# A change to a kernel

A Trainium2 kernel in Tile for eight cores. Each change is traced through the code before it is run; then its result is given, and at the end why.

## The inputs

From the reference program:

~~~python
D_MODEL = 1024
BATCH = 1
SEQ = 256
DEPTH = 1
HEAD_DIM = 64
N_HEADS_A = 8
N_KV_A = 2
GROUP_A = N_HEADS_A // N_KV_A
N_HEADS_B = 8
WINDOW = 128
WIN_BLOCK = 128
T5_BUCKETS = 32
T5_MAX_DIST = 128
GRID_W = 64
NA_ROWS = 8
NA_COLS = 16
PEER_HEADS = 8
PEER_KEYS = 128
N_EXPERTS = PEER_KEYS * PEER_KEYS
PEER_QDIM = 256
PEER_HALF = PEER_QDIM // 2
PEER_TOPK = 16
PEER_CHUNK = 128
EPS = 1e-6
NEG = -1e30
W_QA = N_HEADS_A * HEAD_DIM
W_KVA = N_KV_A * HEAD_DIM
W_B = N_HEADS_B * HEAD_DIM
D_MIX = W_QA + W_B
D_IN = W_QA + 2 * W_KVA + 3 * W_B
IN_SPLITS = [W_QA, W_QA + W_KVA, W_QA + 2 * W_KVA, W_QA + 2 * W_KVA + W_B, W_QA + 2 * W_KVA + 2 * W_B]
kernel_name = "hymba_window_natten_peer_block"
_drawn_inputs = setup_float32
def setup_float32(seed: int = 0) -> dict:
    key = jax.random.key(0)
    ks = jax.random.split(key, 20)
    f32 = jnp.float32
    D = D_MODEL
    nrm = lambda k, shape, s: jax.random.normal(k, shape, f32) * s
    return {
        "x": nrm(ks[0], (BATCH, SEQ, D), 1.0),
        "c": nrm(ks[1], (BATCH, D), 1.0),
        "w_ada": nrm(ks[2], (DEPTH, D, 6 * D), 0.5 * D ** -0.5),
        "b_ada": nrm(ks[3], (DEPTH, 6 * D), 0.02),
        "norm1_g": 1.0 + nrm(ks[4], (DEPTH, D), 0.02),
        "w_in": nrm(ks[5], (DEPTH, D, D_IN), D ** -0.5),
        "sink_a": nrm(ks[6], (DEPTH, N_HEADS_A), 0.5),
        "t5_table": nrm(ks[7], (T5_BUCKETS, N_HEADS_A), 0.3),
        "rpb_b": nrm(ks[8], (DEPTH, N_HEADS_B, 2 * NA_ROWS - 1, 2 * NA_COLS - 1), 0.3),
        "out_norm_a": 1.0 + nrm(ks[9], (DEPTH, W_QA), 0.02),
        "out_norm_b": 1.0 + nrm(ks[10], (DEPTH, W_B), 0.02),
        "w_out": nrm(ks[11], (DEPTH, D_MIX, D), D_MIX ** -0.5),
        "norm2_g": 1.0 + nrm(ks[12], (DEPTH, D), 0.02),
        "w_query": nrm(ks[13], (DEPTH, D, PEER_HEADS * PEER_QDIM), D ** -0.5),
        "sub_keys": nrm(ks[14], (DEPTH, PEER_HEADS, 2, PEER_KEYS, PEER_HALF), PEER_HALF ** -0.5),
        "u_experts": nrm(ks[15], (DEPTH, N_EXPERTS, D), D ** -0.5),
        "v_experts": nrm(ks[16], (DEPTH, N_EXPERTS, D), 1.0),
        "final_g": 1.0 + nrm(ks[17], (D,), 0.02),
    }
def setup_float32(seed=0):
    import zlib
    import numpy as np
    out = dict(_drawn_inputs(seed))
    spreads = {}
    factors = {'norm1_g': 4.043,
     'sink_a': 8.0,
     'out_norm_a': 57.817,
     'out_norm_b': 56.133,
     'final_g': 25.518,
     'norm2_g': 15.888}
    for name, (base, spread) in spreads.items():
        noise = np.random.default_rng([zlib.crc32(name.encode()), seed]).standard_normal(out[name].shape)
        drawn = base * np.exp(spread * noise) if base else spread * noise
        out[name] = __import__('jax').numpy.asarray(drawn.astype(out[name].dtype))
    for name, factor in factors.items():
        out[name] = (out[name] * factor).astype(out[name].dtype)
    return out
def setup_inputs():
    return {k: jnp.asarray(v).astype(jnp.bfloat16) for k, v in setup_float32(0).items()}
~~~

## The kernel

This version passes the check below.

~~~python
import math
import numpy as np
import ml_dtypes
import concourse.bass as bass
from concourse import mybir
from concourse.masks import make_identity
F32 = mybir.dt.float32
F32R = mybir.dt.float32r
BF = mybir.dt.bfloat16
I32 = mybir.dt.int32
AF = mybir.ActivationFunctionType
OP = mybir.AluOpType
AX = mybir.AxisListType
EPS = 1e-6
NEG = -1e30
SHARD = ("core_a", "core_b", "hbm")
GROUPS = [list(range(8))]
def input_shard_spec():
    return {
        "c": (None, SHARD),
        "w_ada": (None, SHARD, None),
        "w_query": (None, None, SHARD),
        "sub_keys": (None, SHARD, None, None, None),
        "u_experts": (None, SHARD, None),
        "v_experts": (None, SHARD, None),
        "t5_table": (None, SHARD),
        "sink_a": (None, SHARD),
        "rpb_b": (None, SHARD, None, None),
    }
def t5_onehot():
    rel = np.arange(-255, 256)
    n = np.abs(rel)
    nf = np.maximum(n, 1).astype(np.float32)
    large = 8 + (np.log(nf / np.float32(8)) / np.float32(math.log(16.0)) * np.float32(8)).astype(np.int32)
    large = np.minimum(large, 15)
    bucket = np.where(rel > 0, 16, 0) + np.where(n < 8, n, large)
    oh = np.zeros((33, 511), np.float32)
    oh[bucket, np.arange(511)] = 8.0
    oh[:32, n > 128] = 0.0
    oh[32, n > 128] = 1.0
    return oh.astype(ml_dtypes.bfloat16)
def window_mask():
    cq = np.arange(64)
    st = np.clip(cq - 8, 0, 48)
    ck = np.arange(64)
    ok = (ck[None] >= st[:, None]) & (ck[None] < st[:, None] + 16)
    m = np.where(ok, 0.0, NEG)
    return np.tile(m, (2, 4)).astype(ml_dtypes.bfloat16)
def const_b():
    blk = np.kron(np.eye(2), np.ones((64, 64)))
    iota = np.tile(np.arange(128), (128, 1))
    sel = np.zeros((128, 2, 32))
    for r in range(8):
        for i in range(16):
            for c in range(2):
                sel[r * 16 + i, c, c * 16 + i] = 1.0
    same_t = np.kron(np.ones((8, 8)), np.eye(16))
    rs8 = np.zeros((128, 128))
    for base in (0, 64):
        rs8[base:base + 8] = np.kron(np.eye(8), np.ones((1, 16)))
    parts = [blk, iota, sel.reshape(128, 64), same_t, rs8]
    return np.concatenate(parts, 1).astype(ml_dtypes.bfloat16)
def kernel(tc, ins, outs):
    nc = tc.nc
    out = outs[0]
    ET = mybir.EngineType
    PE, ACT, DVE, POOL, SP = nc.tensor, nc.scalar, nc.vector, nc.gpsimd, nc.sync
    def dep(later, earlier):
        tc.add_manual_dep(later.ins, earlier.ins.name,
                          mybir.DependencyInfo(mybir.DependencyClass.Sync, mybir.DependencyReason.DATA), reason="pace")
    def bc(ap, axis, n):
        a = ap.unsqueeze(axis)
        shp = list(a.shape)
        shp[axis] = n
        return a.to_broadcast(shp)
    def exchange(dst, src, **kw):
        with tc.collective(replica_groups=GROUPS, shared_outs=[dst], sems=1) as cc:
            (recv,) = cc.sems
            inc = cc.remote_dma_broadcast_einops(dst, src, remote_sem=recv, **kw)
            cc.wait_inc(recv, inc, acquire=[dst])
    with tc.sbuf_pool(name="sb", bufs=1) as sb, tc.psum_pool(name="pm", bufs=1) as pm, \
            tc.tile_pool(name="dr", bufs=1, space=bass.MemoryType.DRAM) as dr, \
            tc.manual_schedule(engines={ET.PE, ET.Activation, ET.DVE, ET.SP}):
        early_cm = tc.sbuf_pool(name="early", bufs=1)
        early = early_cm.__enter__()
        late = None
        def t(name, shape, dt=F32):
            return sb.tile(shape, dt, name=name)
        def te(name, shape, dt=F32):
            return early.tile(shape, dt, name=name)
        def tl(name, shape, dt=F32):
            return late.tile(shape, dt, name=name)
        def ps(bank, shape, dt=F32):
            return pm.tile(shape, dt, name=f"bank{bank}", tag=f"bank{bank}", bufs=1)
        c_sb = t("c_sb", [128, 1], BF)
        ACT.dma_start(out=c_sb[:], in_=ins["c"][:, :].rearrange("a p -> p a"))
        t5c = t("t5c", [32, 1], BF)
        ACT.dma_start(out=t5c[:], in_=ins["t5_table"][:, :])
        ACT.preload_act_table_set("natural_log_exp_and_others")
        x_sb = te("x_sb", [128, 2, 1024], BF)
        for u in range(2):
            SP.dma_start(out=x_sb[:, u], in_=ins["x"][0, u * 128:(u + 1) * 128, :])
        wadaA = te("wadaA", [128, 2048], BF)
        SP.dma_start(out=wadaA[:], in_=ins["w_ada"][0, :, 0:2048])
        oh_d = nc.inline_tensor(t5_onehot(), name="t5oh")
        oh = te("oh", [33, 511], BF)
        ACT.dma_start(out=oh[:], in_=oh_d[:, :])
        wz = t("wz", [128, 640], BF)
        DVE.memset(wz[:], 0.0)
        E = te("E", [64, 7, 127], BF)
        DVE.memset(E[:], 0.0)
        rp = te("rp", [64, 7, 31], BF)
        ACT.dma_start(out=rp[:], in_=ins["rpb_b"][0, :, 4:11, :].to_broadcast([64, 7, 31]))
        wm_d = nc.inline_tensor(window_mask(), name="wm_c")
        wmask = te("wmask", [128, 256], BF)
        vecs = t("vecs", [80, 128], BF)
        POOL.dma_start(out=vecs[0:48, :], in_=ins["b_ada"][0].rearrange("(a b) -> a b", b=128))
        POOL.dma_start(out=vecs[48:56, :], in_=ins["norm1_g"][0].rearrange("(a b) -> a b", b=128))
        ident_t = t("ident", [128, 128], BF)
        make_identity(nc, ident_t[:])
        ident = ident_t[:]
        sinkb = t("sinkb", [128, 1], BF)
        POOL.dma_start(out=sinkb[:], in_=ins["sink_a"][0:1, 0:1].to_broadcast([128, 1]))
        POOL.dma_start(out=wmask[:], in_=wm_d[:, :])
        vecs2 = t("vecs2", [96, 128], BF)
        pid = SP.partition_id()
        kv = pid // 4
        win = te("win", [128, 6, 8, 64], BF)
        W = ins["w_in"][0]
        def load_win(g, base, off):
            return SP.dma_start(out=win[:, g], in_=W[:, base:base + 512 if base in (0, 768, 1280, 1792) else base + 128]
                                .rearrange("(k p) n -> p k n", p=128)[:, :, bass.ds(off, 64)])
        load_win(1, 512, kv * 64)
        warm_ps = ps(7, [128, 512])
        def warm(n):
            for _ in range(n):
                PE.matmul(warm_ps[:], wz[:, 0:128], wz[:, 128:640], start=True, stop=True, skip_group_check=True)
        warm(8)
        t5w = te("t5w", [33, 128], BF)
        DVE.memset(t5w[:], NEG)
        eps = t("eps", [128, 1])
        DVE.memset(eps[:], EPS)
        ones_t = t("ones", [128, 128], BF)
        DVE.memset(ones_t[:], 1.0)
        ones = ones_t[:]
        class Ada:
            def __init__(self, name, w, n, bank, pa=None):
                self.n, self.name = n, name
                self.pa = ps(bank, [128, n, 2])[:] if pa is None else pa
                for m in range(n):
                    PE.matmul(self.pa[:, m, :], w[:, m * 128:(m + 1) * 128], chl[:], start=True, stop=True, skip_group_check=True)
            def send(self):
                self.a1 = t(self.name + "1", [128, self.n])
                self.sent = DVE.tensor_reduce(out=self.a1[:], in_=self.pa, axis=AX.X, op=OP.add)
                self.a8 = t(self.name + "8", [128, 8, self.n])
                exchange(self.a8[:], self.a1[:], repeat="R p f -> S p R f")
                return self
            def reduce(self):
                red = t(self.name + "r", [128, self.n])
                DVE.tensor_reduce(out=red[:], in_=self.a8[:].rearrange("p r n -> p n r"), axis=AX.X, op=OP.add)
                return red
        ss = t("ss", [128, 2, 2])
        sm = t("sm", [128, 2])
        rstd = t("rstd", [128, 2])
        junk = te("junk", [128, 512], BF)
        junk3 = te("junk3", [128, 512], BF)
        xT = [ps(b, [128, 2, 256]) for b in range(4)]
        dhl = {}
        t5s = te("t5s", [128, 511], BF)
        d5 = dr.tile([128 * 511 + 512], BF, name="d5")
        dE = dr.tile([64 * 889 + 1024], BF, name="dE")
        def sqx(u):
            ACT.activation(junk[:], x_sb[:, u, 0:512], AF.Square, accum_out=ss[:, u, 0:1])
            DVE.scalar_tensor_tensor(out=junk3[:], in0=x_sb[:, u, 512:1024], scalar=1.0, in1=x_sb[:, u, 512:1024], op0=OP.mult, op1=OP.mult,
                                     accum_out=ss[:, u, 1:2])
        def sumx(u):
            DVE.tensor_add(sm[:, u:u + 1], ss[:, u, 0:1], ss[:, u, 1:2])
            ACT.activation(rstd[:, u:u + 1], sm[:, u:u + 1], AF.Ln, scale=1.0 / 1024, bias=eps[:])
            ACT.activation(rstd[:, u:u + 1], rstd[:, u:u + 1], AF.Exp, scale=-0.5)
        def diag(u):
            dh = te(f"dh{u}", [128, 128], BF)
            dl = te(f"dl{u}", [128, 128], BF)
            DVE.tensor_scalar(out=dh[:], in0=ident, scalar1=rstd[:, u:u + 1], scalar2=None, op0=OP.mult)
            DVE.scalar_tensor_tensor(out=dl[:], in0=ident, scalar=rstd[:, u:u + 1], in1=dh[:], op0=OP.mult, op1=OP.subtract)
            dhl[u] = dh, dl
        def transpose_x(u):
            dh, dl = dhl[u]
            for k in range(8):
                o = xT[k // 2][:, k % 2, u * 128:(u + 1) * 128]
                PE.matmul(o, x_sb[:, u, k * 128:(k + 1) * 128], dh[:], start=True, stop=False)
                PE.matmul(o, x_sb[:, u, k * 128:(k + 1) * 128], dl[:], start=False, stop=True)
        pt5 = ps(5, [128, 511])
        ce = t("ce", [128, 1])
        cf1 = t("cf1", [128, 1])
        chl = t("chl", [128, 2], BF)
        DVE.tensor_scalar(out=ce[:], in0=c_sb[:], scalar1=-1.0, scalar2=80.0, op0=OP.mult, op1=OP.min)
        DVE.tensor_copy(cf1[:], c_sb[:])
        sqx(0)
        ACT.activation(ce[:], ce[:], AF.Exp)
        sumx(0)
        DVE.tensor_scalar(out=ce[:], in0=ce[:], scalar1=1.0, scalar2=None, op0=OP.add)
        DVE.reciprocal(ce[:], ce[:])
        DVE.tensor_scalar(out=chl[:, 0:1], in0=cf1[:], scalar1=ce[:], scalar2=None, op0=OP.mult)
        DVE.scalar_tensor_tensor(out=chl[:, 1:2], in0=cf1[:], scalar=ce[:], in1=chl[:, 0:1], op0=OP.mult, op1=OP.subtract)
        DVE.tensor_copy(t5w[0:32, :], t5c[:].to_broadcast([32, 128]))
        sqx(1)
        diag(0)
        load_win(0, 0, pid * 64)
        load_win(2, 768, pid * 64)
        load_win(3, 1280, pid * 64)
        adaA = Ada("adaA", wadaA, 16, 4)
        PE.matmul(pt5[:], t5w[:], oh[:], start=True, stop=True)
        ACT.copy(t5s[:], pt5[:])
        sumx(1)
        adaA.send()
        DVE.tensor_scalar(out=E[:, :, 48:79], in0=rp[:], scalar1=8.0, scalar2=None, op0=OP.mult)
        SP.dma_start(out=dE[0:64 * 889].rearrange("(p f) -> p f", f=889), in_=E[:].rearrange("p a b -> p (a b)"))
        SP.dma_start(out=d5[0:128 * 511].rearrange("(p f) -> p f", f=511), in_=t5s[:])
        diag(1)
        transpose_x(0)
        transpose_x(1)
        pv = ps(6, [128, 56], BF)
        PE.transpose(pv[:], vecs[0:56, :], ident[0:56, 0:56])
        vT = t("vT", [128, 56])
        DVE.tensor_copy(vT[:], pv[:])
        warm(4)
        iot = []
        lab_n = t("lab_n", [128, 256], I32)
        iot.append(POOL.iota(lab_n[:], [[0, 2], [1, 128]], base=0, channel_multiplier=0))
        lab_c = t("lab_c", [128, 70], I32)
        iot.append(POOL.iota(lab_c[:, 0:32], [[16, 2], [1, 16]], base=0, channel_multiplier=0))
        iot.append(POOL.iota(lab_c[:, 32:62], [[16, 6], [1, 5]], base=32, channel_multiplier=0))
        iot.append(POOL.iota(lab_c[:, 62:70], [[16, 8]], base=128, channel_multiplier=0))
        load_win(4, 640, kv * 64)
        load_win(5, 1792, pid * 64)
        cb_d = nc.inline_tensor(const_b(), name="cb_c")
        cb = t("cb", [128, 576], BF)
        SP.dma_start(out=cb[:], in_=cb_d[:, :])
        xo = te("xo", [32, 1024], BF)
        for v in range(2):
            SP.dma_start(out=xo[16 * v:16 * v + 16, :], in_=ins["x"][0, bass.ds(pid * 16 + 128 * v, 16), :])
        SP.dma_start(out=vecs2[0:8, :], in_=ins["norm2_g"][0].rearrange("(a b) -> a b", b=128))
        SP.dma_start(out=vecs2[8:16, 0:64], in_=ins["out_norm_a"][0].rearrange("(a b) -> a b", b=64))
        SP.dma_start(out=vecs2[8:16, 64:128], in_=ins["out_norm_b"][0].rearrange("(a b) -> a b", b=64))
        SP.dma_start(out=vecs2[64:72, :], in_=ins["final_g"].rearrange("(a b) -> a b", b=128))
        bbx = te("bbx", [128, 2, 508], BF)
        bax = te("bax", [128, 2, 256], BF)
        d5v = d5[127:127 + 128 * 510].rearrange("(p f) -> p f", f=510)
        SP.dma_start(out=bax[:], in_=bass.AP(tensor=d5v.tensor, offset=d5v.offset, ap=[[510, 128], [128, 2], [1, 256]]))
        ba = [bax[:, 1 - u, :] for u in range(2)]
        for r2 in range(2):
            o = (1 - r2) * 127 + 63
            dEv = dE[o:o + 64 * 888].rearrange("(p f) -> p f", f=888)
            SP.dma_start(out=bbx[r2 * 64:r2 * 64 + 64],
                         in_=bass.AP(tensor=dEv.tensor, offset=dEv.offset, ap=[[888, 64], [254, 2], [1, 508]]))
        wadaB = te("wadaB", [128, 3072], BF)
        SP.dma_start(out=wadaB[:, 0:1536], in_=ins["w_ada"][0, :, 2048:3584])
        SP.dma_start(out=wadaB[:, 1536:3072], in_=ins["w_ada"][0, :, 3584:5120])
        blk, iota, sel = cb[:, 0:128], cb[:, 128:256], cb[:, 256:320]
        chain = []
        def paced(i, d=3):
            chain.append(i)
            if len(chain) > d:
                dep(chain[-1], chain[-1 - d])
            return i
        wout = te("wout", [128, 8, 1024], BF)
        wo_src = ins["w_out"][0].rearrange("(h r p) n -> h p r n", h=2, p=64)
        for c4 in range(4):
            for h in range(2):
                cs = slice(c4 * 256, (c4 + 1) * 256)
                paced(SP.dma_start(out=wout[h * 64:(h + 1) * 64, :, cs], in_=wo_src[h][:, :, cs]), 4)
        U = [sb.tile([128, 1024], BF, name=f"U{i}", tag="UV", bufs=20) for i in range(16)]
        V = [sb.tile([128, 1024], BF, name=f"V{i}", tag="UV", bufs=20) for i in range(16)]
        def load_u(i, d):
            return paced(SP.dma_start(out=U[i][:], in_=ins["u_experts"][0, i * 128:(i + 1) * 128, :]), d)
        for i in range(2):
            load_u(i, 4)
        wq = t("wq", [128, 8, 256], BF)
        wq_src = ins["w_query"][0].rearrange("(k p) n -> p k n", p=128)
        for h in range(2):
            paced(SP.dma_start(out=wq[:, 4 * h:4 * h + 4], in_=wq_src[:, 4 * h:4 * h + 4]), 4)
        sk = t("sk", [128, 2, 128], BF)
        paced(SP.dma_start(out=sk[:], in_=ins["sub_keys"][0, 0].rearrange("s n c -> n s c")), 4)
        load_u(2, 4)
        load_u(3, 3)
        wadaC = t("wadaC", [128, 1024], BF)
        held = [load_u(4, 3)]
        for i in range(5, 16):
            load_u(i, 3)
        paced(SP.dma_start(out=wadaC[:], in_=ins["w_ada"][0, :, 5120:6144]))
        for i in range(16):
            paced(SP.dma_start(out=V[i][:], in_=ins["v_experts"][0, i * 128:(i + 1) * 128, :]))
        winr = te("winr", [128, 8, 384], F32R)
        def cast(g, eng):
            dst = (0, 2, 1, 3, 4, 5)[g]
            return (eng.copy if eng is ACT else eng.tensor_copy)(winr[:, :, dst * 64:(dst + 1) * 64], win[:, g])
        cast(1, POOL)
        casts = [cast(0, POOL), cast(2, POOL)]
        sink8 = te("sink8", [128, 1], BF)
        DVE.tensor_scalar(out=sink8[:], in0=sinkb[:], scalar1=8.0, scalar2=None, op0=OP.mult)
        adaT = t("adaT", [128, 6, 8])
        adaf = adaT[:].rearrange("p g k -> p (g k)")
        sh1, sc1, ga1, sh2, sc2, ga2 = (adaT[:, g, :] for g in range(6))
        redA = adaA.reduce()
        DVE.tensor_add(adaf[:, 0:16], redA[:], vT[:, 0:16])
        G1 = t("G1", [128, 8])
        DVE.scalar_tensor_tensor(out=G1[:], in0=sc1, scalar=1.0, in1=vT[:, 48:56], op0=OP.add, op1=OP.mult)
        hT = te("hT", [128, 8, 256], F32R)
        korder = (0, 2, 1, 3, 4, 6, 5, 7)
        for k in range(8):
            src = xT[k // 2][:, k % 2, :]
            if (k // 2) % 2 == 0:
                ACT.activation(hT[:, k, :], src, AF.Identity, scale=G1[:, k:k + 1], bias=sh1[:, k:k + 1])
            else:
                DVE.tensor_scalar(out=hT[:, k, :], in0=src, scalar1=G1[:, k:k + 1], scalar2=sh1[:, k:k + 1], op0=OP.mult, op1=OP.add)
        casts += [cast(3, POOL), cast(4, POOL), cast(5, POOL)]
        for c_ in casts:
            dep(c_, adaA.sent)
        pq = ps(5, [128, 256])
        warm(2)
        pkk = ps(6, [128, 256])
        p4 = ps(4, [128, 512])
        pvv = p4[:, 0:256].rearrange("p (u d) -> p u d", u=2)
        for j, k in enumerate(korder):
            PE.matmul(pq[:], winr[:, k, 0:128], hT[:, k, :], start=(j == 0), stop=(j == 7))
            PE.matmul(pkk[:], winr[:, k, 128:256], hT[:, k, :], start=(j == 0), stop=(j == 7))
        qT = te("qT", [128, 256], F32R)
        kT = te("kT", [128, 256], F32R)
        bb = te("bb", [128, 2, 256], BF)
        ACT.copy(qT[:], pq[:])
        DVE.tensor_copy(kT[:], pkk[:])
        for u in range(2):
            DVE.tensor_tensor(out=bb[:, u, :].rearrange("p (r c) -> p r c", c=64), in0=bbx[:, 1 - u, :].rearrange("p (r c) -> p r c", c=127)[:, :, 0:64],
                              in1=wmask[:].rearrange("p (r c) -> p r c", c=64), op=OP.add)
        def vproj(u):
            for j, k in enumerate(korder):
                PE.matmul(pvv[:, u, :], hT[:, k, u * 128:(u + 1) * 128], winr[:, k, 256:384], start=(j == 0), stop=(j == 7))
        order = [(u, X) for X in (0, 1) for u in range(2)]
        sps = {}
        for n, (u, X) in enumerate(order):
            sps[X, u] = ps(n, [128, 257 if X == 0 else 256])
        for X in range(2):
            for u in range(2):
                s = sps[X, u]
                bias = ba[u] if X == 0 else bb[:, u, :]
                if X == 0:
                    PE.matmul(s[:, 256:257], ident, sink8[:], start=True, stop=False, skip_group_check=True)
                PE.matmul(s[:, 0:256], ident, bias, start=(X == 1), stop=False, skip_group_check=True)
            for u in range(2):
                PE.matmul(sps[X, u][:, 0:256], qT[X * 64:X * 64 + 64, u * 128:(u + 1) * 128], kT[X * 64:X * 64 + 64, :],
                          start=False, stop=True, skip_group_check=True)
        vproj(0)
        vproj(1)
        adaB = Ada("adaB", wadaB, 24, None, p4[:, 256:304].rearrange("p (n c) -> p n c", c=2))
        v_sb = t("v_sb", [128, 2, 128], BF)
        zs, pfs, pbs = {}, {}, {}
        def soft_a(u, X):
            mx = t(f"mx{X}{u}", [128, 1])
            DVE.reduce_max(mx[:], sps[X, u][:], axis=AX.X)
            DVE.tensor_scalar(out=mx[:], in0=mx[:], scalar1=-0.125, scalar2=None, op0=OP.mult)
            W_ = 257 if X == 0 else 256
            p = te(f"p{X}{u}", [128, 257])
            z = t(f"z{X}{u}", [128, 1])
            ACT.activation(p[:, 0:W_], sps[X, u][:], AF.Exp, bias=mx[:], scale=0.125, accum_out=z[:])
            zs[X, u], pfs[X, u] = z, p
        pT = [ps(6, [128, 2, 256], BF), ps(5, [128, 2, 256], BF)]
        def soft_b(u, X):
            z, p = zs[X, u], pfs[X, u]
            DVE.reciprocal(z[:], z[:])
            pb = te(f"pb{X}{u}", [128, 256], BF)
            DVE.tensor_scalar(out=pb[:], in0=p[:, 0:256], scalar1=z[:], scalar2=None, op0=OP.mult)
            for kc in range(2):
                PE.transpose(pT[X][:, kc, u * 128:(u + 1) * 128], pb[:, kc * 128:(kc + 1) * 128], ident)
        pTs = [te(f"pTs{X}", [128, 2, 256], BF) for X in range(2)]
        soft_a(0, 0)
        soft_a(1, 0)
        soft_a(0, 1)
        soft_a(1, 1)
        adaB.send()
        soft_b(0, 0)
        warm(1)
        soft_b(1, 0)
        warm(1)
        soft_b(0, 1)
        soft_b(1, 1)
        ACT.copy(v_sb[:], pvv)
        ACT.copy(pTs[0][:], pT[0][:])
        po = ps(0, [128, 256])
        DVE.tensor_copy(pTs[1][:], pT[1][:])
        for X in range(2):
            for kc in range(2):
                PE.matmul(po[X * 64:X * 64 + 64, :], v_sb[:, kc, X * 64:X * 64 + 64], pTs[X][:, kc, :], start=(kc == 0), stop=(kc == 1))
        oT = t("oT", [128, 8, 32], BF)
        DVE.tensor_copy(oT[:].rearrange("p s (u i) -> p u s i", u=2), po[:].rearrange("p (u s i) -> p u s i", u=2, i=16))
        mT = t("mT", [128, 8, 32], BF)
        exchange(mT[:], oT[:], rearrange="R p S f -> S p R f")
        pv2 = ps(5, [128, 16], BF)
        PE.transpose(pv2[:], vecs2[0:16, :], ident[0:16, 0:16])
        vT2 = t("vT2", [128, 16])
        DVE.tensor_copy(vT2[:], pv2[:])
        onorm = vT2[:, 8:16]
        pxo = ps(2, [128, 8, 32], BF)
        for k in range(8):
            PE.transpose(pxo[:, k, :], xo[:, k * 128:(k + 1) * 128], ident[0:32, 0:32])
        prf = ps(6, [128, 128])
        PE.matmul(prf[:], cb[64:72, 448:576], vecs2[64:72, :], start=True, stop=True)
        fgn = t("fgn", [128, 128])
        samet = t("samet", [128, 128])
        onesr = t("onesr", [128, 128], F32R)
        xoT = t("xoT", [128, 8, 32])
        ACT.copy(xoT[:], pxo[:])
        identf_t = t("identf", [128, 128])
        ACT.copy(identf_t[:], ident)
        identf = identf_t[:]
        ACT.copy(fgn[:], prf[:])
        NPRE = 4
        UT = t("UT", [128, 16, 8, 128], BF)
        gz = t("gz", [128, 16, 2, 128], BF)
        def ut(n, eng):
            pu = ps((7, 0, 1, 3)[n] if n < NPRE else (3, 7)[n % 2], [128, 8, 128], BF)
            for k in range(8):
                PE.transpose(pu[:, k, :], U[n][:, k * 128:(k + 1) * 128], ident)
            if eng is None:
                return pu
            (ACT.copy if eng is ACT else DVE.tensor_copy)(UT[:, n], pu[:])
        warm(3)
        sq = t("sq", [128, 8, 32], BF)
        DVE.tensor_mul(sq[:], mT[:], mT[:])
        mo = t("mo", [128, 8, 32])
        DVE.tensor_mul(mo[:], mT[:], bc(onorm, 2, 32))
        pss = ps(3, [128, 32])
        for r in range(8):
            PE.matmul(pss[:], blk, sq[:, r, :], start=(r == 0), stop=(r == 7))
        rn = t("rn", [128, 32])
        ACT.activation(rn[:], pss[:], AF.Ln, scale=1.0 / 512, bias=eps[:])
        ACT.activation(rn[:], rn[:], AF.Exp, scale=-0.5)
        mx_ = t("mixed", [128, 8, 32], BF)
        DVE.tensor_mul(mx_[:], mo[:], bc(rn[:], 1, 8))
        px1 = [ps(4, [128, 4, 32]), ps(5, [128, 4, 32])]
        for dk in range(8):
            for r in range(8):
                PE.matmul(px1[dk // 4][:, dk % 4, :], wout[:, r, dk * 128:(dk + 1) * 128], mx_[:, r, :], start=(r == 0), stop=(r == 7))
        redB = adaB.reduce()
        DVE.tensor_add(adaf[:, 16:40], redB[:], vT[:, 16:40])
        G2 = t("G2", [128, 8])
        DVE.scalar_tensor_tensor(out=G2[:], in0=sc2, scalar=1.0, in1=vT2[:, 0:8], op0=OP.add, op1=OP.mult)
        x1 = t("x1", [128, 8, 32])
        sq2 = t("sq2", [128, 8, 32], BF)
        hg = t("hg", [128, 8, 32])
        ps2 = ps(6, [128, 32])
        hv = [slice(0, 4), slice(4, 8)]
        for h in hv:
            DVE.tensor_mul(x1[:, h], px1[h.start // 4][:], bc(ga1[:, h], 2, 32))
            DVE.tensor_add(x1[:, h], x1[:, h], xoT[:, h])
            ACT.activation(sq2[:, h], x1[:, h], AF.Square)
        pu1 = ut(0, None)
        for r in range(8):
            PE.matmul(ps2[:], ones, sq2[:, r, :], start=(r == 0), stop=(r == 7))
        DVE.tensor_mul(hg[:], x1[:], bc(G2[:], 2, 32))
        rn2 = t("rn2", [128, 32])
        ACT.activation(rn2[:], ps2[:], AF.Ln, scale=1.0 / 1024, bias=eps[:])
        ACT.activation(rn2[:], rn2[:], AF.Exp, scale=-0.5)
        ACT.copy(UT[:, 0], pu1[:])
        DVE.tensor_mul(hg[:], hg[:], bc(rn2[:], 1, 8))
        h2 = t("h2", [128, 8, 32], BF)
        for h_ in held:
            dep(h_, DVE.tensor_add(h2[:], hg[:], bc(sh2, 2, 32)))
        h2a = t("h2a", [128, 8, 8, 32], BF)
        exchange(h2a[:], h2[:], repeat="R p k t -> S p R k t")
        def h2u(k):
            return h2a[:, :, k, :].rearrange("p r (u i) -> p u r i", u=2)
        early_cm.__exit__(None, None, None)
        late_cm = tc.sbuf_pool(name="late", bufs=1, reuse_waits="tile")
        late = late_cm.__enter__()
        def zz_(n2):
            pz = ps(n2 % 2, [128, 2, 256])
            for nn in range(2):
                for k in range(8):
                    PE.matmul(pz[:, nn, :], UT[:, 2 * n2 + nn, k, :], h2u(k), start=(k == 0), stop=(k == 7))
            ACT.activation(gz[:, 2 * n2:2 * n2 + 2].rearrange("p n u t -> p (n u t)"), pz[:].rearrange("p n t -> p (n t)"), AF.Gelu_apprx_tanh)
        pk = ps(6, [128, 2, 128], BF)
        for s in range(2):
            PE.transpose(pk[:, s, :], sk[:, s, :], ident)
        kTs = t("kTs", [128, 2, 128], F32R)
        DVE.tensor_copy(kTs[:], pk[:])
        ut(1, DVE)
        ut(2, ACT)
        ut(3, DVE)
        ACT.preload_act_table_set("gelu_apprx_tanh_and_others")
        pqq = [ps(5, [128, 2, 128]), ps(6, [128, 2, 128])]
        sc_ps = [ps(4, [128, 256]), ps(2, [128, 256])]
        qs = [t(f"qs{u}", [128, 2, 128], F32R) for u in range(2)]
        def qmm(u, s):
            for k in range(8):
                PE.matmul(pqq[u][:, s, :], wq[:, k, s * 128:(s + 1) * 128], h2a[:, :, k, u * 16:(u + 1) * 16], start=(k == 0), stop=(k == 7))
        def smm(u):
            for s in range(2):
                PE.matmul(sc_ps[u][:, s * 128:(s + 1) * 128], qs[u][:, s, :], kTs[:, s, :], start=True, stop=True)
        qmm(0, 0)
        qmm(0, 1)
        DVE.tensor_copy(qs[0][:], pqq[0][:])
        qmm(1, 0)
        smm(0)
        qmm(1, 1)
        ACT.copy(qs[1][:], pqq[1][:])
        iotaX = t("iotaX", [128, 128, 16], BF)
        POOL.tensor_copy(iotaX[:], bc(iota, 2, 16))
        Ls, Os, Grs = {}, {}, {}
        tk = {}
        def topk_a(u):
            se = t(f"se{u}", [128, 256])
            DVE.scalar_tensor_tensor(out=se[:].bitcast(I32), in0=sc_ps[u][:].bitcast(I32), scalar=-128, in1=lab_n[:],
                                     op0=OP.bitwise_and, op1=OP.bitwise_or)
            vv = t(f"vv{u}", [128, 2, 16])
            row = [se[:, s * 128:(s + 1) * 128] for s in range(2)]
            for s in range(2):
                DVE.max(out=vv[:, s, 0:8], in_=row[s])
            for s in range(2):
                DVE.match_replace(out=row[s], in_to_replace=vv[:, s, 0:8], in_values=row[s], imm_value=-3.0e38)
            for s in range(2):
                DVE.max(out=vv[:, s, 8:16], in_=row[s])
            cd = t(f"cd{u}", [128, 70])
            a, b = vv[:, 0, :], vv[:, 1, :]
            DVE.tensor_tensor(out=cd[:, 0:32].rearrange("p (i j) -> p i j", i=2), in0=bc(a[:, 0:2], 2, 16), in1=bc(b, 1, 2), op=OP.add)
            DVE.tensor_tensor(out=cd[:, 32:62].rearrange("p (i j) -> p i j", i=6), in0=bc(a[:, 2:8], 2, 5), in1=bc(b[:, 0:5], 1, 6), op=OP.add)
            DVE.tensor_tensor(out=cd[:, 62:70], in0=a[:, 8:16], in1=b[:, 0:1].to_broadcast([128, 8]), op=OP.add)
            iv = t(f"iv{u}", [128, 2, 16], I32)
            DVE.tensor_scalar(out=iv[:], in0=vv[:].bitcast(I32), scalar1=127, scalar2=None, op0=OP.bitwise_and)
            DVE.scalar_tensor_tensor(out=cd[:].bitcast(I32), in0=cd[:].bitcast(I32), scalar=-256, in1=lab_c[:],
                                     op0=OP.bitwise_and, op1=OP.bitwise_or)
            ivb = t(f"ivb{u}", [128, 2, 16], BF)
            POOL.tensor_copy(ivb[:], iv[:])
            vk = t(f"vk{u}", [128, 16])
            DVE.max(out=vk[:, 0:8], in_=cd[:])
            DVE.match_replace(out=cd[:], in_to_replace=vk[:, 0:8], in_values=cd[:], imm_value=-3.0e38)
            nm = t(f"nm{u}", [128, 1])
            DVE.tensor_scalar(out=nm[:], in0=vk[:, 0:1], scalar1=-0.5, scalar2=None, op0=OP.mult)
            DVE.max(out=vk[:, 8:16], in_=cd[:])
            tk[u] = vk, nm, vv, ivb
        def topk_t(u):
            vk, nm, vv, ivb = tk[u]
            th = t(f"th{u}", [128, 16])
            ACT.activation(th[:], vk[:], AF.Tanh, bias=nm[:], scale=0.5)
            tk[u] = vk, nm, vv, ivb, th
        def topk_b(u):
            vk, nm, vv, ivb, th = tk[u]
            ij = t(f"ij{u}", [128, 2, 16], I32)
            DVE.tensor_scalar(out=ij[:, 0, :], in0=vk[:].bitcast(I32), scalar1=255, scalar2=4, op0=OP.bitwise_and, op1=OP.logical_shift_right)
            DVE.tensor_scalar(out=ij[:, 1, :], in0=vk[:].bitcast(I32), scalar1=15, scalar2=None, op0=OP.bitwise_and)
            ijb = t(f"ijb{u}", [128, 2, 16], BF)
            DVE.tensor_copy(ijb[:], ij[:])
            L = t(f"L{u}", [128, 48], BF)
            eq = t(f"eq{u}", [128, 2, 16, 16], BF)
            lab_i = iota[:, 0:16]
            for s in range(2):
                DVE.tensor_tensor(out=eq[:, s], in0=bc(ijb[:, s, :], 2, 16), in1=bc(lab_i, 1, 16), op=OP.is_equal)
            for s in range(2):
                DVE.tensor_tensor(out=eq[:, s], in0=eq[:, s], in1=bc(ivb[:, s, :], 1, 16), op=OP.mult)
            with nc.allow_low_precision("integers below 128 are exact in bf16"):
                DVE.tensor_reduce(out=L[:, 0:32].rearrange("p (s k) -> p s k", s=2), in_=eq[:], axis=AX.X, op=OP.add)
            dn = t(f"dn{u}", [128, 16])
            DVE.tensor_scalar(out=dn[:], in0=th[:], scalar1=-1.0, scalar2=1.0, op0=OP.mult, op1=OP.add)
            DVE.reciprocal(dn[:], dn[:])
            zz = t(f"zz{u}", [128, 1])
            ex = t(f"ex{u}", [128, 16])
            DVE.scalar_tensor_tensor(out=ex[:], in0=th[:], scalar=1.0, in1=dn[:], op0=OP.add, op1=OP.mult, accum_out=zz[:])
            DVE.reciprocal(zz[:], zz[:])
            DVE.tensor_scalar(out=L[:, 32:48], in0=ex[:], scalar1=zz[:], scalar2=None, op0=OP.mult)
            Lr = t(f"Lr{u}", [16, 3, 8, 16], BF)
            exchange(Lr[:], L[:].rearrange("p (q k) -> p q k", q=3), rearrange="R (S i) q k -> S i q R k")
            Ls[u] = Lr
        def lists_a(u):
            pl = ps(4, [128, 48], BF)
            for qn in range(3):
                PE.transpose(pl[:, qn * 16:(qn + 1) * 16], Ls[u][:, qn].rearrange("i r k -> i (r k)"), ident[0:16, 0:16])
            tk[u] = pl
        def lists_b(u):
            scs = t(f"scs{u}", [128, 48], BF)
            DVE.tensor_copy(scs[:], tk[u][:])
            O1 = Os[u, 1] = tl(f"O1{u}", [128, 128, 16], BF)
            O2 = Os[u, 2] = tl(f"O2{u}", [128, 128, 16], BF)
            DVE.tensor_tensor(out=O2[:], in0=iotaX[:], in1=bc(scs[:, 16:32], 1, 128), op=OP.is_equal)
            DVE.tensor_tensor(out=O2[:], in0=O2[:], in1=bc(scs[:, 32:48], 1, 128), op=OP.mult)
            DVE.tensor_tensor(out=O1[:], in0=iotaX[:], in1=bc(scs[:, 0:16], 1, 128), op=OP.is_equal)
        def gates(u):
            O1, O2 = Os[u, 1], Os[u, 2]
            Gs = tl(f"Gs{u}", [128, 8, 16, 16], BF)
            gview = Gs[:].rearrange("p s n i -> p i (s n)")
            for q4 in range(4):
                pG = ps((5, 6, 2, 4)[q4], [128, 4, 128])
                for ii in range(4):
                    i = q4 * 4 + ii
                    PE.matmul(pG[:, ii, :], O2[:, :, i], O1[:, :, i], start=True, stop=True)
                ACT.copy(gview[:, q4 * 4:q4 * 4 + 4, :], pG[:])
            Gr = tl(f"Gr{u}", [128, 8, 16, 16], BF)
            exchange(Gr[:], Gs[:], rearrange="R p S n i -> S p R n i")
            Grs[u] = Gr
        def uts(*ns):
            for n in ns:
                ut(n, ACT)
        x1p = t("x1p", [128, 2, 8, 16])
        g2d = tl("g2d", [128, 8, 128], F32R)
        g2b = tl("g2b", [128, 1024])
        uts(4, 5)
        zz_(0)
        smm(1)
        topk_a(0)
        topk_t(0)
        topk_b(0)
        uts(6, 7)
        zz_(1)
        topk_a(1)
        uts(8, 9)
        zz_(2)
        topk_t(1)
        topk_b(1)
        adaC = Ada("adaC", wadaC, 8, 2).send()
        uts(10, 11)
        zz_(3)
        lists_a(0)
        uts(12, 13)
        lists_b(0)
        zz_(4)
        uts(14, 15)
        lists_a(1)
        redC = adaC.reduce()
        DVE.tensor_add(adaf[:, 40:48], redC[:], vT[:, 40:48])
        zz_(5)
        gates(0)
        lists_b(1)
        ACT.copy(onesr[:], ones)
        ACT.copy(samet[:], cb[:, 320:448])
        zz_(6)
        DVE.tensor_tensor(out=g2d[:], in0=bc(identf, 1, 8), in1=bc(ga2, 2, 128), op=OP.mult)
        DVE.tensor_copy(x1p[:], x1[:].rearrange("p k (u i) -> p u k i", u=2))
        gates(1)
        zz_(7)
        for h in range(2):
            pgb = ps((4, 6)[h], [128, 512])
            PE.matmul(pgb[:], onesr[:], g2d[:, 4 * h:4 * h + 4].rearrange("p k c -> p (k c)"), start=True, stop=True)
            ACT.copy(g2b[:, h * 512:(h + 1) * 512], pgb[:])
        ACT.preload_act_table_set("natural_log_exp_and_others")
        AT = [tl(f"AT{u}", [128, 16, 8, 16], BF) for u in range(2)]
        py = [[ps(3, [128, 512]), ps(7, [128, 512])], [ps(0, [128, 512])]]
        pyq = [ps(1, [128, 256]), ps(6, [128, 256])]
        yr = []
        def mix(u, n0):
            DVE.tensor_tensor(out=AT[u][:, n0:n0 + 4], in0=gz[:, n0:n0 + 4, u, :].rearrange("p n (r i) -> p n r i", r=8),
                              in1=Grs[u][:, :, n0:n0 + 4, :].rearrange("p r n i -> p n r i"), op=OP.mult)
        def ymm(u, n0, halves=(0, 1)):
            for dh_ in halves:
                for n in range(n0, n0 + 4):
                    PE.matmul(py[u][dh_][:], AT[u][:, n].rearrange("p r i -> p (r i)"), V[n][:, dh_ * 512:(dh_ + 1) * 512],
                              start=(n == 0), stop=(n == 15))
        def ymq(q, n0):
            for n in range(n0, n0 + 4):
                PE.matmul(pyq[q][:], AT[1][:, n].rearrange("p r i -> p (r i)"), V[n][:, 512 + q * 256:768 + q * 256],
                          start=(n == 0), stop=(n == 15))
        ysb = [tl(f"ysb{u}", [128, 1024], BF) for u in range(2)]
        def evac(u, h):
            cs = slice(h * 512, (h + 1) * 512)
            DVE.tensor_mul(ysb[u][:, cs], py[u][h][:], g2b[:, cs])
        def send(u):
            yrr = tl(f"yrr{u}", [128, 1024], BF)
            exchange(yrr[:], ysb[u][:], rearrange="R (S i) f -> S (R i) f")
            yr.append(yrr)
        pyr = {}
        def tail_x(u):
            pyr[u] = ps((2, 4)[u], [128, 128])
            for g in range(4):
                PE.matmul(pyr[u][32 * g:32 * g + 32, :], x1p[:, u, 2 * g:2 * g + 2, :].rearrange("p c i -> p (c i)"), identf,
                          start=True, stop=False, skip_group_check=True)
        def tail_a(u):
            for g in range(4):
                for c in range(2):
                    PE.matmul(pyr[u][32 * g:32 * g + 32, :], sel[:, c * 32:(c + 1) * 32], yr[u][:, (2 * g + c) * 128:(2 * g + c + 1) * 128],
                              start=False, stop=(c == 1), skip_group_check=True)
            s3 = t(f"s3{u}", [128, 1])
            junk2 = tl(f"junk2{u}", [128, 128])
            ACT.activation(junk2[:], pyr[u][:], AF.Square, accum_out=s3[:])
            tk["s3", u] = s3
        def tail_b(u):
            p3 = ps(5, [128, 1])
            PE.matmul(p3[:], samet[:], tk["s3", u][:], start=True, stop=True)
            r3 = t(f"r3{u}", [128, 1])
            ACT.activation(r3[:], p3[:], AF.Ln, scale=1.0 / 1024, bias=eps[:])
            ACT.activation(r3[:], r3[:], AF.Exp, scale=-0.5)
            on = tl(f"on{u}", [128, 128], BF)
            DVE.scalar_tensor_tensor(out=on[:], in0=pyr[u][:], scalar=r3[:], in1=fgn[:], op0=OP.mult, op1=OP.mult)
            oa = tl(f"oa{u}", [128, 8, 128], BF)
            exchange(oa[:], on[:], repeat="R (k i) f -> S (R i) k f", sizes={"k": 8})
            SP.dma_start(out=out[0, u * 128:(u + 1) * 128, :], in_=oa[:].rearrange("p k f -> p (k f)"))
        for n4 in range(4):
            mix(0, 4 * n4)
        for n4 in range(4):
            ymm(0, 4 * n4)
        for n4 in range(4):
            mix(1, 4 * n4)
        evac(0, 0)
        evac(0, 1)
        send(0)
        tail_x(0)
        ymm(1, 0, (0,))
        ymm(1, 4, (0,))
        for q in range(2):
            ymq(q, 0)
        tail_a(0)
        for q in range(2):
            ymq(q, 4)
        tail_b(0)
        for q in range(2):
            ymq(q, 8)
        ymm(1, 8, (0,))
        ymm(1, 12, (0,))
        evac(1, 0)
        for q in range(2):
            ymq(q, 12)
            DVE.tensor_mul(ysb[1][:, 512 + q * 256:768 + q * 256], pyq[q][:], g2b[:, 512 + q * 256:768 + q * 256])
        send(1)
        tail_x(1)
        tail_a(1)
        tail_b(1)
        late_cm.__exit__(None, None, None)
~~~

## The check

Each version is built for the chip and then run in the instruction-level simulator with its race detector on. The run must end, and the outputs must be finite and agree with the reference within bounds. A version can fail by a data race, a semaphore race, a deadlock, NaN or inf, wrong values, a read of memory that it has not written, or a refusal by the build. The simulator fills memory that was never written with NaN and refuses most reads of bytes that still belong to an earlier tile. Tile gives a tile its slot at its first write; tiles of one tag take their slots in the order in which the code first writes them, while other ready work may be reordered; a deadlock over slots is found when the kernel is built.

## Change 1, to the kernel above

~~~diff
--- before.py
+++ after.py
@@ -207,22 +207,24 @@
         diag(0)
         load_win(0, 0, pid * 64)
         load_win(2, 768, pid * 64)
-        load_win(3, 1280, pid * 64)
         adaA = Ada("adaA", wadaA, 16, 4)
         PE.matmul(pt5[:], t5w[:], oh[:], start=True, stop=True)
+        pv = ps(6, [128, 56], BF)
+        PE.transpose(pv[:], vecs[0:56, :], ident[0:56, 0:56])
+        vT = t("vT", [128, 56])
         ACT.copy(t5s[:], pt5[:])
         sumx(1)
         adaA.send()
+        dep(load_win(3, 1280, pid * 64), adaA.sent)
         DVE.tensor_scalar(out=E[:, :, 48:79], in0=rp[:], scalar1=8.0, scalar2=None, op0=OP.mult)
         SP.dma_start(out=dE[0:64 * 889].rearrange("(p f) -> p f", f=889), in_=E[:].rearrange("p a b -> p (a b)"))
         SP.dma_start(out=d5[0:128 * 511].rearrange("(p f) -> p f", f=511), in_=t5s[:])
         diag(1)
+        DVE.tensor_copy(vT[:], pv[:])
+        sink8 = te("sink8", [128, 1], BF)
+        DVE.tensor_scalar(out=sink8[:], in0=sinkb[:], scalar1=8.0, scalar2=None, op0=OP.mult)
         transpose_x(0)
         transpose_x(1)
-        pv = ps(6, [128, 56], BF)
-        PE.transpose(pv[:], vecs[0:56, :], ident[0:56, 0:56])
-        vT = t("vT", [128, 56])
-        DVE.tensor_copy(vT[:], pv[:])
         warm(4)
         iot = []
         lab_n = t("lab_n", [128, 256], I32)
@@ -235,14 +237,6 @@
         load_win(5, 1792, pid * 64)
         cb_d = nc.inline_tensor(const_b(), name="cb_c")
         cb = t("cb", [128, 576], BF)
-        SP.dma_start(out=cb[:], in_=cb_d[:, :])
-        xo = te("xo", [32, 1024], BF)
-        for v in range(2):
-            SP.dma_start(out=xo[16 * v:16 * v + 16, :], in_=ins["x"][0, bass.ds(pid * 16 + 128 * v, 16), :])
-        SP.dma_start(out=vecs2[0:8, :], in_=ins["norm2_g"][0].rearrange("(a b) -> a b", b=128))
-        SP.dma_start(out=vecs2[8:16, 0:64], in_=ins["out_norm_a"][0].rearrange("(a b) -> a b", b=64))
-        SP.dma_start(out=vecs2[8:16, 64:128], in_=ins["out_norm_b"][0].rearrange("(a b) -> a b", b=64))
-        SP.dma_start(out=vecs2[64:72, :], in_=ins["final_g"].rearrange("(a b) -> a b", b=128))
         bbx = te("bbx", [128, 2, 508], BF)
         bax = te("bax", [128, 2, 256], BF)
         d5v = d5[127:127 + 128 * 510].rearrange("(p f) -> p f", f=510)
@@ -256,6 +250,14 @@
         wadaB = te("wadaB", [128, 3072], BF)
         SP.dma_start(out=wadaB[:, 0:1536], in_=ins["w_ada"][0, :, 2048:3584])
         SP.dma_start(out=wadaB[:, 1536:3072], in_=ins["w_ada"][0, :, 3584:5120])
+        SP.dma_start(out=cb[:], in_=cb_d[:, :])
+        xo = te("xo", [32, 1024], BF)
+        for v in range(2):
+            SP.dma_start(out=xo[16 * v:16 * v + 16, :], in_=ins["x"][0, bass.ds(pid * 16 + 128 * v, 16), :])
+        SP.dma_start(out=vecs2[0:8, :], in_=ins["norm2_g"][0].rearrange("(a b) -> a b", b=128))
+        SP.dma_start(out=vecs2[8:16, 0:64], in_=ins["out_norm_a"][0].rearrange("(a b) -> a b", b=64))
+        SP.dma_start(out=vecs2[8:16, 64:128], in_=ins["out_norm_b"][0].rearrange("(a b) -> a b", b=64))
+        SP.dma_start(out=vecs2[64:72, :], in_=ins["final_g"].rearrange("(a b) -> a b", b=128))
         blk, iota, sel = cb[:, 0:128], cb[:, 128:256], cb[:, 256:320]
         chain = []
         def paced(i, d=3):
@@ -268,24 +270,24 @@
         for c4 in range(4):
             for h in range(2):
                 cs = slice(c4 * 256, (c4 + 1) * 256)
-                paced(SP.dma_start(out=wout[h * 64:(h + 1) * 64, :, cs], in_=wo_src[h][:, :, cs]), 4)
+                paced(SP.dma_start(out=wout[h * 64:(h + 1) * 64, :, cs], in_=wo_src[h][:, :, cs]), 4 if c4 < 2 else 3)
         U = [sb.tile([128, 1024], BF, name=f"U{i}", tag="UV", bufs=20) for i in range(16)]
         V = [sb.tile([128, 1024], BF, name=f"V{i}", tag="UV", bufs=20) for i in range(16)]
         def load_u(i, d):
             return paced(SP.dma_start(out=U[i][:], in_=ins["u_experts"][0, i * 128:(i + 1) * 128, :]), d)
         for i in range(2):
-            load_u(i, 4)
+            load_u(i, 3)
         wq = t("wq", [128, 8, 256], BF)
         wq_src = ins["w_query"][0].rearrange("(k p) n -> p k n", p=128)
         for h in range(2):
-            paced(SP.dma_start(out=wq[:, 4 * h:4 * h + 4], in_=wq_src[:, 4 * h:4 * h + 4]), 4)
+            paced(SP.dma_start(out=wq[:, 4 * h:4 * h + 4], in_=wq_src[:, 4 * h:4 * h + 4]), 3)
         sk = t("sk", [128, 2, 128], BF)
-        paced(SP.dma_start(out=sk[:], in_=ins["sub_keys"][0, 0].rearrange("s n c -> n s c")), 4)
-        load_u(2, 4)
-        load_u(3, 3)
+        paced(SP.dma_start(out=sk[:], in_=ins["sub_keys"][0, 0].rearrange("s n c -> n s c")), 3)
+        for i in range(2, 5):
+            load_u(i, 3)
         wadaC = t("wadaC", [128, 1024], BF)
-        held = [load_u(4, 3)]
-        for i in range(5, 16):
+        held = [load_u(5, 3)]
+        for i in range(6, 16):
             load_u(i, 3)
         paced(SP.dma_start(out=wadaC[:], in_=ins["w_ada"][0, :, 5120:6144]))
         for i in range(16):
@@ -296,8 +298,6 @@
             return (eng.copy if eng is ACT else eng.tensor_copy)(winr[:, :, dst * 64:(dst + 1) * 64], win[:, g])
         cast(1, POOL)
         casts = [cast(0, POOL), cast(2, POOL)]
-        sink8 = te("sink8", [128, 1], BF)
-        DVE.tensor_scalar(out=sink8[:], in0=sinkb[:], scalar1=8.0, scalar2=None, op0=OP.mult)
         adaT = t("adaT", [128, 6, 8])
         adaf = adaT[:].rearrange("p g k -> p (g k)")
         sh1, sc1, ga1, sh2, sc2, ga2 = (adaT[:, g, :] for g in range(6))
@@ -329,9 +329,6 @@
         bb = te("bb", [128, 2, 256], BF)
         ACT.copy(qT[:], pq[:])
         DVE.tensor_copy(kT[:], pkk[:])
-        for u in range(2):
-            DVE.tensor_tensor(out=bb[:, u, :].rearrange("p (r c) -> p r c", c=64), in0=bbx[:, 1 - u, :].rearrange("p (r c) -> p r c", c=127)[:, :, 0:64],
-                              in1=wmask[:].rearrange("p (r c) -> p r c", c=64), op=OP.add)
         def vproj(u):
             for j, k in enumerate(korder):
                 PE.matmul(pvv[:, u, :], hT[:, k, u * 128:(u + 1) * 128], winr[:, k, 256:384], start=(j == 0), stop=(j == 7))
@@ -339,7 +336,7 @@
         sps = {}
         for n, (u, X) in enumerate(order):
             sps[X, u] = ps(n, [128, 257 if X == 0 else 256])
-        for X in range(2):
+        def scores(X):
             for u in range(2):
                 s = sps[X, u]
                 bias = ba[u] if X == 0 else bb[:, u, :]
@@ -349,9 +346,9 @@
             for u in range(2):
                 PE.matmul(sps[X, u][:, 0:256], qT[X * 64:X * 64 + 64, u * 128:(u + 1) * 128], kT[X * 64:X * 64 + 64, :],
                           start=False, stop=True, skip_group_check=True)
+        scores(0)
         vproj(0)
         vproj(1)
-        adaB = Ada("adaB", wadaB, 24, None, p4[:, 256:304].rearrange("p (n c) -> p n c", c=2))
         v_sb = t("v_sb", [128, 2, 128], BF)
         zs, pfs, pbs = {}, {}, {}
         def soft_a(u, X):
@@ -374,6 +371,11 @@
         pTs = [te(f"pTs{X}", [128, 2, 256], BF) for X in range(2)]
         soft_a(0, 0)
         soft_a(1, 0)
+        for u in range(2):
+            DVE.tensor_tensor(out=bb[:, u, :].rearrange("p (r c) -> p r c", c=64), in0=bbx[:, 1 - u, :].rearrange("p (r c) -> p r c", c=127)[:, :, 0:64],
+                              in1=wmask[:].rearrange("p (r c) -> p r c", c=64), op=OP.add)
+        scores(1)
+        adaB = Ada("adaB", wadaB, 24, None, p4[:, 256:304].rearrange("p (n c) -> p n c", c=2))
         soft_a(0, 1)
         soft_a(1, 1)
         adaB.send()
@@ -413,11 +415,11 @@
         ACT.copy(identf_t[:], ident)
         identf = identf_t[:]
         ACT.copy(fgn[:], prf[:])
-        NPRE = 4
+        NPRE = 5
         UT = t("UT", [128, 16, 8, 128], BF)
         gz = t("gz", [128, 16, 2, 128], BF)
         def ut(n, eng):
-            pu = ps((7, 0, 1, 3)[n] if n < NPRE else (3, 7)[n % 2], [128, 8, 128], BF)
+            pu = ps((7, 0, 1, 3, 7)[n] if n < NPRE else (3, 7)[n % 2], [128, 8, 128], BF)
             for k in range(8):
                 PE.transpose(pu[:, k, :], U[n][:, k * 128:(k + 1) * 128], ident)
             if eng is None:
@@ -486,6 +488,7 @@
         ut(1, DVE)
         ut(2, ACT)
         ut(3, DVE)
+        ut(4, ACT)
         ACT.preload_act_table_set("gelu_apprx_tanh_and_others")
         pqq = [ps(5, [128, 2, 128]), ps(6, [128, 2, 128])]
         sc_ps = [ps(4, [128, 256]), ps(2, [128, 256])]
@@ -601,9 +604,9 @@
         x1p = t("x1p", [128, 2, 8, 16])
         g2d = tl("g2d", [128, 8, 128], F32R)
         g2b = tl("g2b", [128, 1024])
-        uts(4, 5)
         zz_(0)
         smm(1)
+        uts(5)
         topk_a(0)
         topk_t(0)
         topk_b(0)
~~~

### Trace

1. The hunks, in order.
 - `load_win(3, ...)` moves after `adaA.send()` and gains `dep(..., adaA.sent)`. The `pv` transpose (bank 6) moves before `transpose_x`. The `vT` copy and `sink8` move to just after `diag(1)`.
 - The SP loads of `cb`, `xo` and `vecs2` move behind the two `wadaB` loads.
 - The pacing depths change: `wout` 4/3, and U0, U1, `wq`, `sk`, U2 to 3. U4 leaves `held` and U5 enters.
 - The `bb` adds move after `soft_a(1, 0)`. The score loop becomes `scores(X)`, called for 0 before `vproj` and for 1 after the `bb` adds. `adaB` (bank 4, columns 256:304) follows `scores(1)`.
 - `NPRE` becomes 5 with bank 7 for `ut(4)`. `ut(4, ACT)` precedes the gelu preload, and `uts(5)` follows `smm(1)`.

2. Can the new SP dependency close a cycle? `adaA.sent` is the DVE `tensor_reduce` in `send`, set before the `dep` line reads it, and `load_win` returns the DMA instruction. That reduce needs `adaA`'s matmuls, hence `wadaA` (SP, issued much earlier) and `chl`. `chl` needs `c_sb` and the `ce` exponent. DVE work ahead of it needs `x_sb` (SP, first), `t5c` (ACT DMA) and `ident` (POOL). None of these comes from an SP DMA behind `load_win(3)`. The dE and d5 stores sit behind it and wait for DVE and ACT work that does not need win group 3. `cast(3, POOL)` reads `win[:, 3]` and is traced after its new load. No cycle.

3. Can the earlier `pv` stall PE against itself? PE order is now the `adaA` matmuls, `pt5`, the `pv` transpose, then `transpose_x(0)`. The transpose needs `vecs[0:56]` (two POOL DMAs) and `ident` (POOL), all traced earlier and waiting on nothing from PE. Bank 6 has no earlier tile, since warm uses 7, `pt5` 5, `adaA` 4 and `xT` 0 to 3. Its next tile is `pkk`, whose first write waits for the `vT` copy that reads `pv`. DVE reaches that copy after `diag(1)`, which needs `sumx(1)`: ACT's work there is the `t5s` copy of `pt5`, then Ln and Exp. `pt5` precedes the `pv` transpose on PE. The first `vT` reader is the `adaf[:, 0:16]` add, still later. Closed.

4. `sink8` is written once, from `sinkb`, whose POOL DMA is traced near the top. Its reader is the column-256 matmul in `scores(0)`. DVE would wait on that DMA, but the POOL work traced before `sink8` that waits on DVE waits on `adaA.sent`, which precedes `sink8` on DVE. No cycle, and the bytes are written before the read.

5. Who reads `cb`, `xo` and `vecs2` before their moved loads? `blk, iota, sel` are only slices, taken after the moved load. `pv2` reads `vecs2[0:16]`, `prf` reads `vecs2[64:72]` and `cb[64:72]`, and `pxo` reads `xo`. All stand after the `oT` exchange in the text, so each gets a tracked wait. The SP DMAs ahead of them read dE and d5, whose stores are earlier on SP and ordered as tile accesses. The Trainium skill's DMA page says queue order does not order a DMA that reads another's bytes; here the dependency on the `dr` tiles supplies the wait, and the move does not touch it.

6. Pacing. For d=3 the newest DMA waits for `chain[-4]`, always an earlier entry, so the chain itself cannot cycle. The first trips are `wout` 0 to 3 with depth 4 and `wout` 4 to 7 with depth 3; entry 4 waits on entry 1. U0 is entry 8 and waits on 5. The held load, U5, waits on the `h2` add. What does `h2` need from SP? The SP DMAs ahead of `wadaB`, and `wout`, `vecs2`, `xo`, `cb`, `wadaB` and U0 for `ut(0, None)`, all ahead of U5. `wq`, `sk` and U1 to U4 are ahead too. So SP can block at U5 without starving `h2`.

7. Slots of tag UV: 20. U0 to U15 take 16 and V0 to V3 the other four. V4 waits for U0's release by `ut(0)`, and V15 for U11's by `ut(11)`. Are those transposes behind anything needing V? V is first read in `ymm`, after all the `uts`. `wadaC` is issued before V0, so `adaC` does not wait for it. The final output DMAs come last on SP. Closed.

8. The score split. `sps` banks are [0,0]→0, [0,1]→1, [1,0]→2, [1,1]→3, previously `xT`, released once `hT` is written. For X=0: column 256 with start=True, the bias with start=False over cleared bits, so it overwrites, then q·k accumulates. For X=1 the bias has start=True. Each bank has its own group, so no group clears another's bits. `bb` is written by DVE before `scores(1)` in the text. DVE runs `soft_a(0,0)`, `soft_a(1,0)`, then the adds, needing only banks 0 and 1 plus `bbx` and `wmask`. PE then runs `scores(1)`, and DVE's `soft_a(0,1)` waits for it. Does PE wait on DVE while DVE waits on later PE work? No: the two earlier maxima depend on `scores(0)`, which is already issued.

9. Bank 4: `adaB` starts 24 groups beside `pvv`. The PSUM page of the Trainium skill says `first_mm` clears bits over the bank and leaves data. Both `vproj` groups have stopped before, so `pvv` keeps its sums until `ACT.copy(v_sb[:], pvv)`. That copy is on another engine in the same bank, but `adaB`'s matmuls are traced earlier and same-bank pairs are serialised. `adaB.send()` still follows the construction. Closed.

10. Banks for `ut`: n=0 takes 7, 1→0, 2→1, 3→3, 4→7, 5→7, 6→3, 15→7. The tuple has five entries, so index 4 is valid. Could `warm_ps` still use bank 7? The last `warm(3)` precedes `ut(0)`. `ut(4)` waits for the ACT copy of `pu1`, issued before `h2`; that copy follows Ln/Exp on ACT and needs no later PE work. `ut(5)` waits for `ut(4)`'s ACT copy. All precede `py` on 3 and 7.

11. Is every `UT` part written before its reader? `zz_(0)` reads 0 and 1; `zz_(1)` reads 2 and 3; `zz_(2)` reads 4 and 5. `ut(4)` is before `qmm`, and `uts(5)` before `topk_a(0)` and thus before `zz_(2)`. `zz_(0)` takes bank 0 from `ut(1)`, copied by DVE earlier. `smm(1)` writes bank 2, last held by `pxo`, and needs `qs[1]`, whose ACT copy precedes the gelu. No ACT-PE loop arises.

12. Early-pool sizes are unchanged and only their order differs; late tiles wait per tile through `reuse_waits="tile"`. The riskiest new access is the held U5 in front of every later SP load, closed by U0 to U4 preceding it and the first use of U5 lying after `h2`. The forecast is a pass.

Verdict before the run: it passes the check (chance of passing: 90 in 100).

### Result

The version passed the check.

## Why change 1 passed

A near version read memory that it had not written, or went out of bounds:

~~~text
concourse.bass_interp.WorkerFailure: Worker process crashed during simulation: 1 (exit code 1), 2 (exit code 1), 3 (exit code 1), 4 (exit code 1), 5 (exit code 1), 6 (exit code 1), 7 (exit code 1), 8 (exit code 1)
Worker 1 raised RuntimeError: Attempt to read data for sbuf tensor bb_424 (id: 90) accessed memory that's uninitialized
(The other workers' errors are in this exception's `raised`, and on stderr.)
~~~

From that version to this one:

~~~diff
--- before.py
+++ after.py
@@ -350,6 +350,4 @@
         vproj(0)
         vproj(1)
-        scores(1)
-        adaB = Ada("adaB", wadaB, 24, None, p4[:, 256:304].rearrange("p (n c) -> p n c", c=2))
         v_sb = t("v_sb", [128, 2, 128], BF)
         zs, pfs, pbs = {}, {}, {}
@@ -377,4 +375,6 @@
             DVE.tensor_tensor(out=bb[:, u, :].rearrange("p (r c) -> p r c", c=64), in0=bbx[:, 1 - u, :].rearrange("p (r c) -> p r c", c=127)[:, :, 0:64],
                               in1=wmask[:].rearrange("p (r c) -> p r c", c=64), op=OP.add)
+        scores(1)
+        adaB = Ada("adaB", wadaB, 24, None, p4[:, 256:304].rearrange("p (n c) -> p n c", c=2))
         soft_a(0, 1)
         soft_a(1, 1)
~~~

The easiest place to break was the split of the score loop, because the two adds that fill `bb` moved from before the scores to after `soft_a(1, 0)`. In this version `scores(1)` is called directly after those adds. Its matmul `PE.matmul(s[:, 0:256], ident, bias, start=(X == 1), ...)` with `bias = ba[u] if X == 0 else bb[:, u, :]` is therefore traced as a reader of bytes already written, and Tile makes PE wait for DVE.

The near version differs only in where `scores(1)` and `adaB` stand: right after `vproj(1)`, ahead of the adds. There the matmul is traced first, so no write of `bb` exists for it to wait on. The message reports such a read: "sbuf tensor bb_424 ... accessed memory that's uninitialized". `scores(0)` can stay early because it reads `ba` and `sink8`, both written above it.

The rule comes from the code order and the tracing model: of the writes to its bytes, Tile by itself makes a read depend only on those traced before it. `adaB` moves along with `scores(1)` and still precedes `adaB.send()`; it reads `wadaB` and `chl`, so its place is not what the message is about.

On a chip. No chip run of this version is shown, and a pass in the simulator leaves that open.

The trace in hindsight. The forecast was right. Step 8 decided it: `bb` is written before `scores(1)` in the text, with the DVE and PE order free of a cycle. The result settles that doubt and the banks, slots and pacing of this build. Step 12 named the held U5 as "The riskiest new access", but the near version's run shows the `bb` read as the place that broke when two lines stood elsewhere; step 8 had already closed it. Step 12 also says U5 stands "in front of every later SP load", which agrees with the order of the loads on SP; the chain alone makes no load before U8 wait for U5. Recounted for step 6: `wout` gives entries 0 to 7, of which 0 to 3 add no wait because `len(chain) > d` is false at depth 4, so entry 4 is the first that waits; U0 is entry 8 and waits on entry 5; 16 U and 4 V tiles fill the 20 slots.

To carry over. When a block that writes a tile is moved later and its readers are split into calls, check that each call reading that tile stands after the write in the traced text, since a read placed earlier gets no wait.
